# One transformer layer: two attentions, cross-attention and a gated feed-forward network

A Trainium2 kernel in Tile, and a series of changes to it. Each change is traced through the code, then its result is given.

The kernel computes one layer for 512 tokens of width 2048: two gated self-attentions, a cross-attention over 256 memory rows and a gated feed-forward network, with a normalisation after the two self-attentions together, after the cross-attention and after the feed-forward network. The float32 operands of the large products are each split on ScalarE and VectorE into a high and a low part, and `mm3` adds three matmuls per product into a PSUM bank. `Feed` streams the weights through `wst` with three slots for each of `raw`, `wh` and `wl`, while generators held in `Sides` are stepped between matmuls to interleave attention work. The gate and up products of each of the eleven feed-forward groups are built from seven half-size products, whose weight sums `Quarters` forms in slots of `rp` and splits into slots of `wst`. Tile inserts all the semaphores and gives each tile its slot at its first write, in code order within a tag.

## The inputs

The reference program's inputs, by name, type and shape:

~~~text
x: float32 [1, 512, 2048]
mem: float32 [1, 256, 2048]
rel_bias_table: float32 [32, 24]
w_in: float32 [1, 2048, 8448]
sinks: float32 [1, 16]
lambda_q1: float32 [1, 64]
lambda_k1: float32 [1, 64]
lambda_q2: float32 [1, 64]
lambda_k2: float32 [1, 64]
subln_w: float32 [1, 128]
w_branch_a: float32 [1, 1024, 2048]
w_branch_b: float32 [1, 1024, 2048]
w_o: float32 [1, 2048, 2048]
ln1_g: float32 [1, 2048]
ln1_b: float32 [1, 2048]
w_cq: float32 [1, 2048, 512]
w_mem_kv: float32 [1, 2048, 1024]
w_co: float32 [1, 512, 2048]
ln2_g: float32 [1, 2048]
ln2_b: float32 [1, 2048]
w_gate_up: float32 [1, 2048, 11264]
w_down: float32 [1, 5632, 2048]
ln3_g: float32 [1, 2048]
ln3_b: float32 [1, 2048]
~~~

## The kernel

This version passes the check below. Parts that the changes do not touch are left out, as marked.

~~~python
import math
from contextlib import ExitStack
import numpy as np
import concourse.bass as bass
import concourse.tile as tile
from concourse import mybir
from concourse.masks import make_identity
from concourse._compat import with_exitstack
F32 = mybir.dt.float32
F32R = mybir.dt.float32r
AF = mybir.ActivationFunctionType
ALU = mybir.AluOpType
AX = mybir.AxisListType
P = 128
S = 512
D = 2048
NT = S // P
KD = D // P
HA, HB, HC = 16, 8, 4
FF = 5632
MEM = 256
NB = 32
EPS = 1e-5
NEG = -1e30
ALPHA = 2.0 ** 0.25
LAM_INIT = 0.8 - 0.6 * math.exp(-0.0)
U = 640
G2 = 256
HALF = (slice(0, 64), slice(64, 128))
FF_BLOCKS = (5, 5, 1)
NF = FF // 512
HK = KD // 2
HT = S // 2
C_KV = 1024
C_QB, C_KB, C_VB, C_GA, C_GB = 1280, 2304, 3328, 4352, 6400
W_IN_BLOCKS = (
# ... lines 37 to 43 left out
QUARTERS = {"11": (0, 0), "12": (0, FF), "22": (D // 2, FF), "21": (D // 2, 0)}
W_GU_BLOCKS = [
# ... lines 46 to 48 left out
def _down_blocks():
    out, k = [], 0
    for n in FF_BLOCKS:
        out += [(k * 512, n * 512, c * 512, 512) for c in range(4)]
        k += n
    return out
W_DOWN_BLOCKS = _down_blocks()
# ... lines 56 to 70 left out
class Sides:
    def __init__(self):
        self.waiting, self.active, self.most = [], [], 2
    def add(self, gen):
        self.waiting.append(gen)
    def _refill(self):
        while self.waiting and len(self.active) < self.most:
            self.active.append([self.waiting.pop(0), 0.0, 0.0])
    def _step(self, a):
        try:
            a[1], a[2] = next(a[0]) or 0.0, 0.0
        except StopIteration:
            self.active.remove(a)
    def tick(self, us):
        self._refill()
        for a in self.active:
            a[2] += us
        for a in self.active:
            if a[2] >= a[1]:
                self._step(a)
                return True
        return False
    def drain(self):
        while self.waiting or self.active:
            if not self.tick(0.25):
                for a in self.active:
                    a[2] += 0.25
@with_exitstack
def layer_kernel(ctx, tc, x, xT, memT, table, onehot, w_in, sinks, lams, subw, w_a, w_b, w_o,
                 lns, lnT, w_cq, w_kv, w_co, w_gu, w_down, out):
    nc = tc.nc
    cp = ctx.enter_context(tc.tile_pool(name="const", bufs=1))
    sm = ctx.enter_context(tc.tile_pool(name="small", bufs=4))
    wst = ctx.enter_context(tc.tile_pool(name="wst", bufs=3))
    phase, side = (ctx.enter_context(ExitStack()) for _ in range(2))
    def open_pool(name, bufs, on, **kw):
        return on.enter_context(tc.tile_pool(name=name, bufs=bufs, reuse_waits="tile", **kw))
    quad = open_pool("quad", 8, phase)
    act = open_pool("act", 51, side)
    dr = ctx.enter_context(tc.tile_pool(name="dr", bufs=1, space=bass.MemoryType.DRAM))
    psp = ctx.enter_context(tc.tile_pool(name="psp", bufs=8, space=bass.MemoryType.PSUM))
    uid = [0]
    def nm(s):
        uid[0] += 1
        return f"{s}_{uid[0]}"
    def at(dt=F32, s="t", pool=None):
        pool = pool or act
        return pool.tile([P, 512], dt, tag=pool.name, name=nm(s))
    def bank(s="ps"):
        return psp.tile([P, 512], F32, tag="ps", name=nm(s))
    def small(n, s="s"):
        return sm.tile([P, n], F32, tag=f"{s}{n}", name=nm(s))
    def f32(ap):
        return ap.bitcast(F32)
    def split(h, l, src, scale=None):
        if scale is None:
            nc.scalar.copy(h, src)
            nc.vector.tensor_sub(l, src, f32(h))
        else:
            nc.scalar.mul(h, src, scale)
            nc.vector.scalar_tensor_tensor(l, src, scale, f32(h), ALU.mult, ALU.subtract)
    def dma(o, i):
        nc.sync.dma_start(o, i)
    def dma_aside(o, i):
        nc.gpsimd.dma_start(o, i)
    def bcast(dst, row):
        dma_aside(dst, row.partition_broadcast(P))
    sides = Sides()
    class Weight:
        def __init__(self, ap, blocks):
            self.ap, self.at, n = ap, {}, 0
            for key, k, g in blocks:
                self.at[key] = (n, k, g)
                n += k * g
        def chunks(self, key):
            off, k, g = self.at[key]
            kt, kc = k // P, 1024 // g
            v = self.ap[off : off + k * g].rearrange("(p k g) -> p k g", p=P, k=kt)
            return [(v[:, k0 : k0 + kc, :], kc, g) for k0 in range(0, kt, kc)]
    class Feed:
        def __init__(self, order):
            self.chunks = [c for w, key in order for c in w.chunks(key)]
            self.keys = [(w, key) for w, key in order for _ in w.chunks(key)]
            self.raw, self.parts = [], []
            self.used = 0
            self.into = {}
            self.limit = next(i for i, (w, _) in enumerate(self.keys) if w is W_dn)
        def load_to(self, n):
            n = min(n, self.limit)
            for src, kc, g in self.chunks[len(self.raw) : n]:
                t = wst.tile([P, 1024], F32, tag="raw", name=nm("raw"))
                v = t.rearrange("p (k g) -> p k g", k=kc)
                step = kc if self.raw else 1
                for k in range(0, kc, step):
                    dma(v[:, k : k + step, :], src[:, k : k + step, :])
                self.raw.append(t)
        def split_to(self, n):
            n = min(n, len(self.chunks), self.limit)
            self.load_to(n)
            while len(self.parts) < n:
                i = len(self.parts)
                _, kc, g = self.chunks[i]
                hl = self.into.get(i) or [
                    wst.tile([P, 1024], F32R, tag=s, name=nm(s)) for s in ("wh", "wl")
                ]
                step = 1024 if i else g
                for c in range(0, 1024, step):
                    split(*(t[:, c : c + step] for t in (*hl, self.raw[i])))
                self.raw[i] = None
                self.parts.append([t.rearrange("p (k g) -> p k g", k=kc) for t in hl])
        def next(self, w, key, ahead=2):
            i = self.used
            assert self.keys[i] == (w, key), (i, key, self.keys[i][1])
            self.used += 1
            self.split_to(i + 1 if i + 1 in self.into else i + 1 + ahead)
            self.load_to(len(self.parts) + 2)
            (h, l), self.parts[i] = self.parts[i], None
            return [(h[:, j, :], l[:, j, :]) for j in range(self.chunks[i][1])]
        def stream(self, w, key, ahead=2):
            k = 0
            for _ in w.chunks(key):
                for h, l in self.next(w, key, ahead):
                    yield k, h, l
                    k += 1
    def mm3(ps, ah, al, bh, bl, start, stop, **kw):
        us = bh.shape[-1] / 2400
        nc.tensor.matmul(ps, ah, bh, start=start, stop=False, **kw)
        sides.tick(us)
        nc.tensor.matmul(ps, ah, bl, start=False, stop=False, **kw)
        sides.tick(us)
        nc.tensor.matmul(ps, al, bh, start=False, stop=stop, **kw)
        sides.tick(us)
    def gemm_t(w, key, xs, before=None, ahead=2):
        ps = [bank() for _ in range(2)]
        last = len(xs) - 1
        for k, wh, wl in feed.stream(w, key, ahead):
            if before:
                before(k)
            xh, xl = xs[k]
            for i in range(2):
                c = slice(i * P, (i + 1) * P)
                mm3(ps[i], wh[:, c], wl[:, c], xh, xl, k == 0, k == last)
        return ps
    def gemm_n(w, key, xs, done, tail=1):
        ps = [bank() for _ in range(NT)]
        last = len(xs) - 1
        n = len(w.chunks(key))
        k0 = 0
        def part(t, k, wh, wl):
            c = slice(t * P, (t + 1) * P)
            mm3(ps[t], xs[k][0][:, c], xs[k][1][:, c], wh, wl, k == 0, k == last)
        for _ in range(n - tail):
            for wh, wl in feed.next(w, key):
                for t in range(NT):
                    part(t, k0, wh, wl)
                k0 += 1
        rest = [hl for i in range(tail) for hl in feed.next(w, key, 2 - i)]
        for t in range(NT):
            for i, (wh, wl) in enumerate(rest):
                part(t, k0 + i, wh, wl)
            done(t, ps[t])
    W_in = Weight(w_in, [(c, D, g) for c, g in W_IN_BLOCKS])
    W_a = Weight(w_a, [(i, 1024, G2) for i in range(8)])
# ... lines 234 to 239 left out
    def order():
        o = [(W_in, C_KV)] + [(W_in, G2 * i) for i in range(4)]
        for hp in range(4):
            if hp % 2 == 0:
                o.append((W_in, C_VB + 256 * hp))
            o += [(W_in, C_QB + G2 * h) for h in (2 * hp, 2 * hp + 1)]
        for c, w in ((C_GA, W_a), (C_GB, W_b)):
# ... lines 247 to 257 left out
    ident = cp.tile([P, P], F32, name="ident")
    make_identity(nc, ident)
    def new_quads(s):
        return [
            (quad.tile([P, 4, S], F32R, tag="quad", name=nm(s + "h")),
             quad.tile([P, 4, S], F32R, tag="quad", name=nm(s + "l")))
            for _ in range(4)
        ]
    def kslices(quads):
        return [(h[:, i, :], l[:, i, :]) for h, l in quads for i in range(4)]
    xs = kslices(new_quads("x"))
    xraw = []
    def x_load(n):
        while len(xraw) < min(n, KD):
            k = len(xraw)
            t = at(s="xraw")
            dma(t, xT[k * P : (k + 1) * P, :])
            xraw.append(t)
    def x_split(k):
        x_load(k + 6)
        if k < KD:
            split(*xs[k], xraw[k])
    x_load(1)
    feed.load_to(1)
# ... lines 282 to 285 left out
    tab = cp.tile([NB + 1, HA + HB], F32, name="tab")
    nc.vector.memset(tab[NB : NB + 1, :], NEG)
    dma_aside(tab[:NB, :], table)
    rv_d = dr.tile([HA + HB, U], F32, name="rv_d")
    rep_d = dr.tile([HA + HB, P, U], F32, name="rep_d")
    ohs = []
    for i, u0, un in ((0, 256, 384), (1, 0, 320), (1, 320, 320)):
        ohs.append(at(s="oh"))
        dma_aside(ohs[-1][: NB + 1, :un], onehot[:, i, u0 : u0 + un])
    def make_rows():
        yield 4.0
        for oh, n0, n, u0, un in ((ohs[0], 0, HA, 256, 384), (ohs[1], HA, HB, 0, 320),
                                  (ohs[2], HA, HB, 320, 320)):
            rp = bank("rp")
            nc.tensor.matmul(rp[:n, :un], tab[:, n0 : n0 + n], oh[: NB + 1, :un],
                             start=True, stop=True)
            rv = at(s="rv")
            nc.vector.tensor_copy(rv[:n, :un], rp[:n, :un])
            dma_aside(rv_d[n0 : n0 + n, u0 : u0 + un], rv[:n, :un])
            yield
        for h0, h1, u0 in ((0, 4, 256), (4, 16, 256), (16, 24, 0)):
            dma_aside(rep_d[h0:h1, :, u0:],
                      rv_d[h0:h1, u0:].unsqueeze(1).broadcast_to([h1 - h0, P, U - u0]))
    sides.add(make_rows())
    def toeplitz(dst, head, j0, n):
        base = rep_d[head, 0:1, 0:1]
        src = bass.AP(base.tensor, base.offset + 127 + j0, [[U - 1, P], [1, n]])
        dma_aside(dst, src)
    sink = cp.tile([P, HA], F32, name="sink")
    bcast(sink, sinks)
    lt = at(s="lt")[:, :256]
    bcast(lt, lams)
    sub_w = cp.tile([P, 1], F32, name="sub_w")
    dma_aside(sub_w, subw.rearrange("(p o) -> p o", o=1))
    ln_gb = cp.tile([P, 6, KD], F32, name="ln_gb")
    dma_aside(ln_gb, lnT)
    mhalf = cp.tile([P, 4], F32, name="mhalf")
    nc.vector.memset(mhalf, -0.5)
    ps = gemm_t(W_in, C_KV, xs, before=lambda k: x_split(k + 2))
    kd = [[at(F32R, "kd") for _ in range(2)] for _ in range(2)]
    kh, kl = at(F32R, "kh"), at(F32R, "kl")
    split(kh, kl, ps[0])
    for g in range(2):
        for half in (g, 1 - g):
            for i, part in enumerate((kh, kl)):
                dma_aside(kd[g][i][HALF[half], :], part[HALF[g], :])
    vat = at(s="vat")
    nc.scalar.copy(vat, ps[1])
    vd = [[at(F32R, "vd") for _ in range(2)] for _ in range(2)]
    def make_va():
        vp = bank("vp")
        for t in range(NT):
            nc.tensor.transpose(vp[:, t * P : (t + 1) * P], vat[:, t * P : (t + 1) * P], ident)
            yield
        v4 = vp.rearrange("p (k g d) -> p k g d", k=NT, g=2)
        for g in range(2):
            src = v4[:, :, g, :].unsqueeze(2).broadcast_to([P, NT, 2, 64])
            split(*(t.rearrange("p (k r d) -> p k r d", k=NT, r=2) for t in vd[g]), src)
    sides.add(make_va())
    def rsqrt(dst, src, scale):
        n = dst.shape[-1]
        t = small(4, "rs")
        nc.vector.tensor_scalar(t[:, :n], src, scale, EPS, ALU.mult, ALU.add)
        nc.gpsimd.tensor_tensor(dst, t[:, :n], mhalf[:, :n], ALU.pow)
    def stacked(ps):
        h, l = at(F32R, "qh"), at(F32R, "ql")
        split(h, l, ps, 0.125)
        q = [at(F32R, "q2") for _ in range(2)]
        for s in range(2):
            dma_aside(q[s][HALF[s], :], h[HALF[s], :])
            dma_aside(q[s][HALF[1 - s], :], l[HALF[s], :])
        return q
    def scores2(ps, q, k, kl):
        nc.tensor.matmul(ps, q, k, start=True, stop=False)
        yield
        nc.tensor.matmul(ps, q, kl, start=False, stop=True)
        yield
    def cols(i, n=1):
        return slice(i * P, (i + n) * P)
# ... lines 365 to 447 left out
    negsink = cp.tile([P, HA], F32, name="negsink")
# ... lines 449 to 451 left out
    lsum = cp.tile([P, 4], F32, name="lsum")
# ... lines 453 to 457 left out
    neglam = cp.tile([P, 1], F32, name="neglam")
# ... lines 459 to 464 left out
    def load_vb(half):
        vb = [at(s="vb") for _ in range(NT)]
        gemm_n(W_in, C_VB + 512 * half, xs, lambda t, ps: nc.scalar.copy(vb[t], ps))
        return vb
# ... lines 469 to 546 left out
    def gated(c0, w, srcs, first):
        hl = None
        for i in range(8):
            pg = gemm_t(W_in, c0 + G2 * i, xs)
            if hl is None:
                if first is None:
                    while any(o is None for o in srcs):
                        sides.tick(0.25)
                else:
                    sides.drain()
                hl = []
                for t in srcs:
                    hl.append((at(F32R, "oh"), at(F32R, "ol")))
                    split(*hl[-1], t)
            po = gemm_t(w, i, hl)
            for j in range(2):
                m = at(s="m")
                nc.scalar.activation(m, pg[j], AF.Sigmoid)
                nc.vector.tensor_mul(m, m, po[j])
                if first is None:
                    yield m
                else:
                    y = first[2 * i + j]
                    nc.vector.tensor_add(y, y, m)
# ... lines 571 to 574 left out
    for (h, l), m in zip(mix, mixed):
        split(h, l, m)
    class Norm:
        def __init__(self, i, z):
            self.i, self.z = i, z
            self.st = [cp.tile([P, 4, 6], F32, tag=f"st{t}", name=nm("st")) for t in range(NT)]
            self.rows, self.mv, self.scaled = {}, [None] * NT, set()
        def row(self, which, c, t=None):
            if (which, c) not in self.rows:
                t = at(s="lnrow") if t is None else t
                i = 2 * self.i + which
                bcast(t, lns[i : i + 1, c * 512 : (c + 1) * 512])
                self.rows[which, c] = t
            return self.rows[which, c]
        def stats(self, t, c):
            nc.vector.bn_stats(self.st[t][:, c, :], self.z[t][c])
        def moments(self, t):
            mv = sm.tile([P, 4], F32, tag=f"mv{t}", bufs=2, name=nm("mv"))
            nc.vector.bn_aggr(mv[:, 0:2], self.st[t].rearrange("p c s -> p (c s)"))
            neg = sm.tile([P, 1], F32, tag=f"neg{t}", bufs=2, name=nm("neg"))
            nc.vector.tensor_scalar_mul(neg, mv[:, 0:1], -1.0)
            rsqrt(mv[:, 2:3], mv[:, 1:2], 1.0)
            nc.gpsimd.tensor_mul(mv[:, 3:4], neg, mv[:, 2:3])
            self.mv[t] = mv
        def scale(self, t, c, into=None):
            if (t, c) in self.scaled:
                return
            self.scaled.add((t, c))
            old, mv = self.z[t][c], self.mv[t]
            z = self.z[t][c] = old if into is None else into
            nc.scalar.activation(z, old, AF.Identity, bias=mv[:, 3:4], scale=mv[:, 2:3])
            nc.vector.tensor_mul(z, z, self.row(0, c))
        def transposed(self, parts):
            b = ln_gb[:, 2 * self.i + 1, :]
            for k in range(KD):
                if k % 4 == 0:
                    for t in range(NT):
                        self.scale(t, k // 4)
                tp = bank("hT")
                for t in range(NT):
                    nc.tensor.transpose(tp[:, cols(t)], self.z[t][k // 4][:, cols(k % 4)], ident)
                    yield
                h, l = parts[k]
                nc.scalar.activation(h, tp, AF.Identity, bias=b[:, k : k + 1])
                nc.vector.scalar_tensor_tensor(l, tp, b[:, k : k + 1], f32(h), ALU.add,
                                               ALU.subtract)
        def add_bias(self):
            for c in range(4):
                for t in range(NT):
                    z = self.z[t][c]
                    nc.vector.tensor_add(z, z, self.row(1, c))
    side.close()
    act = open_pool("act1", 39, phase)
    zp = open_pool("zp", 16, side, side="right")
    z = [[None] * 4 for _ in range(NT)]
    for t in (2, 3, 0, 1):
        for c in range(4):
            z[t][c] = at(s="z", pool=zp)
    ln1 = Norm(0, z)
    for c in range(4):
        for t in range(NT):
            dma_aside(z[t][c], x[cols(t), c * 512 : (c + 1) * 512])
        ln1.row(0, c)
        def done(t, ps, c=c):
            nc.vector.scalar_tensor_tensor(z[t][c], z[t][c], ALPHA, ps, ALU.mult, ALU.add)
            ln1.stats(t, c)
            if c == 3:
                ln1.moments(t)
# ... lines 643 to 652 left out
    def mem_gemm(i):
        ps = [bank("kv") for _ in range(2)]
        for k, wh, wl in feed.stream(W_kv, i):
            for t in range(2):
                mm3(ps[t], ms[k][0][:, cols(t)], ms[k][1][:, cols(t)], wh, wl, k == 0,
                    k == KD - 1)
        return ps
# ... lines 660 to 665 left out
    def make_kc():
        yield 1.5
        for i in range(2):
            tp = bank("kT")
            for j in range(2):
                for t in range(2):
                    nc.tensor.transpose(tp[:, cols(2 * j + t)], km[t][:, cols(2 * i + j)], ident)
                    yield
            split(*kc[i], tp)
    sides.add(make_kc())
    pcT = [None] * HC
    def attn_c(h, qt):
# ... lines 678 to 680 left out
        for t2 in range(2):
            s_ps = bank("sc")
            for t in range(2):
                q = [part[:, cols(2 * t2 + t)] for part in qt]
                for i, (a, b) in enumerate(((0, 0), (0, 1), (1, 0))):
                    nc.tensor.matmul(s_ps[:, t * MEM : (t + 1) * MEM], q[a], kh[b],
                                     start=i == 0, stop=i == 2)
                    yield
            m, ssum, r = small(2, "mc"), small(2, "sc"), small(2, "rc")
            s3 = s_ps.rearrange("p (t k) -> p t k", t=2)
            nc.vector.tensor_reduce(m, s3, axis=AX.X, op=ALU.max, negate=True)
            p = at(s="pc")
            p3 = p.rearrange("p (t k) -> p t k", t=2)
            for t in range(2):
                nc.scalar.activation(p3[:, t, :], s3[:, t, :], AF.Exp, bias=m[:, t : t + 1],
                                     accum_out=ssum[:, t : t + 1])
            nc.vector.reciprocal(r, ssum)
            for t in range(2):
                nc.vector.tensor_scalar_mul(p3[:, t, :], p3[:, t, :], r[:, t : t + 1])
            ps_.append(p3)
        yield 3.0
        for t2 in range(2):
# ... lines 703 to 708 left out
            for kb in range(2):
                split(*(part[:, cols(2 * t2, 2)] for part in pTs[kb]), tp[:, cols(2 * kb, 2)])
        pcT[h] = pTs
    for qi in range(2):
        ps = gemm_t(W_cq, qi, h1s)
        for j in range(2):
            qt = at(F32R, "qh"), at(F32R, "ql")
            split(*qt, ps[j], 128.0 ** -0.5)
            sides.add(attn_c(2 * qi + j, qt))
    vc = []
    for ps in mem_gemm(1):
        vc.append((at(F32R, "vch"), at(F32R, "vcl")))
        split(*vc[-1], ps)
    sides.drain()
    oc = []
    for h in range(HC):
        o_ps = bank("oc")
        for kb in range(2):
            mm3(o_ps, *(part[:, cols(h)] for part in vc[kb]), *pcT[h][kb], kb == 0, kb == 1)
        oc.append(o_ps)
    ln1.add_bias()
    phase.close()
    rp = open_pool("rp", 11, phase)
    gp = open_pool("gp", 6, phase)
    sps = [open_pool("sp", 1, phase)]
    def rt(s):
        return rp.tile([P, 1024], F32, tag="rp", name=nm(s))
    def st(s, dt=F32R, kind=None):
        if kind is None:
            kind = "FFBBBBRRFFFFRR"[st.n % 14]
            st.n += 1
        return sps[kind == "B"].tile([P, 2048], dt, tag=kind, bufs={"F": 6, "R": 5, "B": 4}[kind],
                                     name=nm(s))
    st.n = 0
    tiles = [st("oc", kind="F").rearrange("p (h q) -> p h q", h=HC) for _ in range(2)]
    for h in range(HC):
        hl = [t[:, h, :] for t in tiles]
        split(*hl, oc[h])
        oc[h] = hl
    def z_tiles():
        both = [[rt("z") for _ in range(2)] for _ in range(NT)]
        return [[both[t][c % 2][:, (c // 2) * 512 : (c // 2) * 512 + 512] for c in range(4)]
                for t in range(NT)]
    class Quarters:
        ORDER = ("11", "t1", "t2", "22", "t3", "21", "t4")
        FIRST = ("11", "21", "t1", "t2", "22", "t3", "t4")
        NEED = {"11": 0, "12": 1, "22": 2, "21": 5}
        EARLY = {"11": 0, "12": 0, "22": 4, "21": 5}
        def __init__(self):
            self.loads = [(28 * g + 4 * (self.NEED if g else self.EARLY)[q] + c, g, q, c)
                          for g in range(NF) for q in self.NEED for c in range(4)]
            self.raw, self.parts, self.made, self.loaded = {}, [], 0, 0
        def src(self, g, q, c):
            i = 16 * g + 4 * list(QUARTERS).index(q) + c
            return w_gu[i * P * 1024 : (i + 1) * P * 1024].rearrange("(p f) -> p f", p=P)
        def load_to(self, n):
            while self.loaded < len(self.loads) and self.loads[self.loaded][0] < n:
                _, g, q, c = self.loads[self.loaded]
                if q == "22" and c < 3:
                    t = wst.tile([P, 1024], F32, tag="raw", name=nm("raw"))
                else:
                    t = rt("r" + q)
                self.raw[g, q, c] = t
                dma(t, self.src(g, q, c))
                if g == 0 and q == "12":
                    self.add(t, "22", c)
                self.loaded += 1
        def add(self, t, q, c):
            nc.gpsimd.dma_start(t, self.src(0, q, c), accum_op=ALU.add)
        def make_to(self, n):
            while self.made < min(n, 28 * NF):
                g, i = divmod(self.made, 28)
                op, c = (self.ORDER if g else self.FIRST)[i // 4], i % 4
                self.load_to(self.made + 1)
                r = {q: self.raw.get((g, q, c)) for q in QUARTERS}
                src = r[{"t1": "11", "t2": "11", "t3": "12", "t4": "21"}.get(op, op)]
                if op == "21" and g == 0:
                    src = wst.tile([P, 1024], F32, tag="raw", name=nm("raw"))
                    dma(src, self.src(g, op, c))
                elif op == "t1" and g:
                    nc.vector.tensor_add(src, src, r["12"])
                elif op == "t2":
                    if g:
                        nc.vector.tensor_add(r["12"], r["12"], r["22"])
                    nc.vector.tensor_add(src, src, r["22"])
                elif op == "t4":
                    nc.vector.tensor_add(src, src, r["11"])
                hl = [wst.tile([P, 1024], F32R, tag=s, name=nm(s)) for s in ("wh", "wl")]
                split(*hl, src)
                if g == 0 and op == "11":
                    self.add(src, "12", c)
                self.parts.append(hl)
                self.made += 1
        def next(self, n):
            self.make_to(n + 3)
            self.load_to(n + 10)
            p, self.parts[n] = self.parts[n], None
            return p
    quarters = Quarters()
    quarters.load_to(4)
    raws = {s: st("raw", F32, "R") for s in ("s1", "a11", "a12", "a21", "a22")}
    ops = {s: st(s, kind="F") for s in ("a11h", "a11l", "a12h", "a12l", "s1h", "s1l")}
    def rows(t, c):
        return t[:, c * 512 : c * 512 + 512]
    def op_split(op, c, raw=None):
        for s in (op + "h", op + "l"):
            if s not in ops:
                ops[s] = st(s, kind="B" if op in ("s2n", "s4") else "R")
        split(rows(ops[op + "h"], c), rows(ops[op + "l"], c), rows(raws[raw or op], c))
    def op_sum(dst, a, b, c, neg=False):
        o, a, b = (rows(raws[s], c) for s in (dst, a, b))
        if neg:
            nc.vector.scalar_tensor_tensor(o, a, -1.0, b, ALU.mult, ALU.subtract)
        else:
            nc.vector.tensor_sub(o, a, b)
    ln2 = Norm(1, z)
    g_col, b_col = (ln_gb[:, 2 + i, :] for i in range(2))
    z_d = [[dr.tile([P, 512], F32, name=nm("z_d")) for _ in range(4)] for _ in range(NT)]
    def normed(t, c, aside=False):
        mv, r = ln2.mv[t], z[t][c]
        if aside:
            nc.scalar.activation(r, r, AF.Identity, bias=mv[:, 3:4], scale=mv[:, 2:3])
        else:
            nc.vector.tensor_scalar(r, r, mv[:, 2:3], mv[:, 3:4], ALU.mult, ALU.add)
        dma_aside(z_d[t][c], r)
    def transposed(half, k0, dst, c):
        tp = bank("hT")
        for i in range(2):
            for t in range(2):
                k = k0 + i
                nc.tensor.transpose(tp[:, cols(2 * i + t)],
                                    z[2 * half + t][k // 4][:, cols(k % 4)], ident)
        o = rows(raws[dst], c)
        for i in range(2):
            q, k = slice(i * 256, i * 256 + 256), k0 + i
            nc.scalar.activation(o[:, q], tp[:, q], AF.Identity, bias=b_col[:, k : k + 1],
                                 scale=g_col[:, k : k + 1])
    def first_half(c):
        op = ("a11", "a12")[c // 4]
        transposed(0, 2 * c, op, c % 4)
        op_split(op, c % 4)
    def second_half(c):
        transposed(1, HK + 2 * c, "a22", c)
        transposed(1, 2 * c, "a21", c)
        op_sum("s1", "a22", "a21", c)
        op_split("s1", c)
    def s3_s2n(c):
        op_sum("a21", "a11", "a21", c)
        op_sum("a11", "a11", "s1", c, True)
        op_split("s2n", c, "a11")
    def s4(c):
        op_sum("a12", "a11", "a12", c, True)
        op_split("s4", c, "a12")
    after = [[] for _ in range(28)]
    for c in range(4):
        for n, f in enumerate((second_half, s3_s2n, s4, lambda c: op_split("s3", c, "a21"),
                               lambda c: op_split("a22", c))):
            after[4 * n + 4 + c].append(lambda f=f, c=c: f(c))
    after[0] = [lambda: first_half(2), lambda: first_half(3),
                lambda: (normed(0, 2), normed(1, 2))]
    after[1] = [lambda: first_half(4), lambda: first_half(5),
                lambda: (normed(0, 3), normed(1, 3))]
    after[2] = [lambda: first_half(6), lambda: first_half(7),
                lambda: (normed(2, 2), normed(3, 2))]
    after[3] = [lambda: (normed(2, 0), normed(3, 0)), lambda: (normed(2, 1), normed(3, 1))]
    after[5].insert(0, lambda: (normed(2, 3), normed(3, 3)))
    PE_order = tc.manual_schedule(engines={mybir.EngineType.PE})
    in_order = tc.manual_schedule(engines={mybir.EngineType.DVE, mybir.EngineType.Activation})
    for c in range(4):
        if c == 3:
            PE_order.__enter__()
            in_order.__enter__()
        def done(t, ps, c=c):
            if c == 3 and t == 1:
                normed(0, 0, True)
                normed(0, 1, True)
            if c == 3 and t == 2:
                first_half(0)
            nc.vector.scalar_tensor_tensor(z[t][c], z[t][c], ALPHA, ps, ALU.mult, ALU.add)
            ln2.stats(t, c)
            if c == 3:
                ln2.moments(t)
            if c == 3 and t == 0:
                quarters.make_to(1)
            if c == 3 and t == 1:
                normed(1, 0)
                normed(1, 1)
            if c == 3 and t == 2:
                first_half(1)
        gemm_n(W_co, c, oc, done, tail=2)
    acts_d = [dr.tile([NT, P, 512], F32, name=nm("acts_d")) for _ in range(NF)]
    OPS = {"11": "a11", "t1": "s1", "t2": "s2n", "22": "s4", "t3": "s3", "21": "a12", "t4": "a22"}
    def seven(g):
        acc = {}
        made = {}
        def product(n, op, s, first, last):
            if s not in acc:
                acc[s] = [bank(s) for _ in range(2)]
            sh, sl = (ops[OPS[op] + i].rearrange("p (k q) -> p k q", k=HK) for i in "hl")
            for c in range(4):
                h, l = quarters.next(28 * g + 4 * n + c)
                for j in range(2):
                    k = 2 * c + j
                    for t in range(2):
                        mm3(acc[s][t], sh[:, k, cols(t)], sl[:, k, cols(t)],
                            h[:, j * 512 : j * 512 + 512], l[:, j * 512 : j * 512 + 512],
                            first and k == 0, last and k == HK - 1, skip_group_check=True)
                if g == 0:
                    for f in after[4 * n + c]:
                        f()
                    if (n, c) == (1, 3):
                        side.close()
                        sps.append(open_pool("sp2", 1, side, side="right"))
        def each(f):
            out = [at(s="g", pool=gp) for _ in range(2)]
            for t in range(2):
                f(t, out[t])
            return out
        def do(n, op):
            if op == "11":
                product(n, op, "x", True, False)
                x = acc["x"]
                made["p1"] = each(lambda t, o: nc.scalar.copy(o, x[t]))
            elif op == "t1":
                product(n, op, "w", True, False)
                w, p1 = acc["w"], made["p1"]
                made["w1"] = each(lambda t, o: nc.vector.tensor_add(o, w[t], p1[t]))
            elif op == "t2":
                product(n, op, "y", True, False)
                y, p1 = acc["y"], made["p1"]
                made["u2"] = each(lambda t, o: nc.vector.tensor_add(o, y[t], p1[t]))
            elif op == "22":
                product(n, op, "w", False, True)
                w, u2 = acc["w"], made["u2"]
                for t in range(2):
                    nc.vector.scalar_tensor_tensor(u2[t], w[t], -1.0, u2[t], ALU.mult,
                                                   ALU.subtract)
                    if "act" in made:
                        up(t)
            elif op == "t3":
                product(n, op, "y", False, False)
                y, w1 = acc["y"], made["w1"]
                for t in range(2):
                    nc.vector.scalar_tensor_tensor(w1[t], y[t], -1.0, w1[t], ALU.mult,
                                                   ALU.subtract)
            elif op == "21":
                product(n, op, "x", False, True)
                made["act"] = acc["x"]
                for t in range(2):
                    nc.scalar.activation(acc["x"][t], acc["x"][t], AF.Silu)
                    if "u2" in made:
                        up(t)
            else:
                product(n, op, "y", False, True)
                y, p1, w1 = acc["y"], made["p1"], made["w1"]
# ... lines 964 to 968 left out
        def up(t):
            u2 = made["u2"]
            nc.vector.tensor_mul(u2[t], u2[t], made["act"][t])
            dma_aside(acts_d[g][t], u2[t])
# ... lines 973 to 996 left out
        def __init__(self, g0, n, on=None):
            self.g0, self.n, self.on = g0, 4 * n, on
        def __len__(self):
            return self.n
        def __getitem__(self, k):
            if self.on:
                self.on(k)
            while hid[self.g0 + k // 4][k % 4] is None:
                sides.tick(0.25)
            return hid[self.g0 + k // 4][k % 4]
# ... lines 1007 to 1021 left out
    for bi, (rows, g0, n) in enumerate(blocks[:-1]):
# ... lines 1023 to 1025 left out
        for c in range(4):
            asked = set()
            def on(k, c=c, bi=bi, n=n, asked=asked):
                if bi == 0 and c == 3 and k % 4 == 0 and 4 <= k <= 4 * (n - 2):
                    if k not in asked:
                        asked.add(k)
                        sides.add(hidden(n + 1 + k // 4))
                if bi == 1 and c == 1 and k == 0 and k not in asked:
                    asked.add(k)
                    sides.add(hidden(NF - 1))
            def done(t, ps, c=c, first=bi == 0):
                if first:
                    for i, f in enumerate((nc.vector.tensor_mul, nc.vector.tensor_add)):
                        f(z[t][c], z[t][c], ln2.row(i, c, at(s="lnrow", pool=gp)
                                                    if t == 0 else None))
                    nc.vector.scalar_tensor_tensor(z[t][c], z[t][c], ALPHA, ps, ALU.mult,
                                                   ALU.add)
                else:
                    nc.vector.tensor_add(z[t][c], z[t][c], ps)
# ... lines 1045 to 1056 left out
    def finish(t, c):
        ln3.scale(t, c)
        eng = nc.gpsimd if t < NT - 1 or c % 2 == 0 else nc.vector
        eng.tensor_add(z[t][c], z[t][c], ln3.row(1, c))
        dma(out[cols(t), c * 512 : (c + 1) * 512], z[t][c])
# ... lines 1062 to 1075 left out
def _blocks(w, blocks):
    parts = []
    for r, k, c, g in blocks:
        b = w[r : r + k, c : c + g].reshape(k // P, P, g).transpose(1, 0, 2)
        parts.append(b.reshape(-1))
    return np.ascontiguousarray(np.concatenate(parts))
def kernel(**inputs):
    import concourse.bacc as bacc
    from concourse.bass_utils import run_bass_kernel_spmd
    a = {k: np.asarray(v) for k, v in inputs.items()}
    w_in = a["w_in"][0].copy()
    qk = w_in[:, C_QB:C_VB].reshape(D, 2, HB, P)
# ... lines 1088 to 1104 left out
        "lns": lns,
        "lnT": lns.reshape(6, KD, P).transpose(2, 0, 1),
        "w_cq": _blocks(a["w_cq"][0], [(0, D, G2 * i, G2) for i in range(2)]),
        "w_kv": _blocks(a["w_mem_kv"][0], [(0, D, 512 * i, 512) for i in range(2)]),
        "w_co": _blocks(a["w_co"][0], [(0, 512, 512 * i, 512) for i in range(4)]),
        "w_gu": _blocks(a["w_gate_up"][0], W_GU_BLOCKS),
        "w_down": _blocks(a["w_down"][0], W_DOWN_BLOCKS),
    }
    nc = bacc.Bacc("TRN2", target_bir_lowering=False, num_devices=1,
                   dynamic_dma_scratch_size=8192)
    arrays, args = {}, []
    for name, v in given.items():
        v = np.ascontiguousarray(v)
        arrays[f"in_{name}"] = v
        args.append(nc.dram_tensor(f"in_{name}", v.shape, mybir.dt.from_np(v.dtype),
                                   kind="ExternalInput").ap())
    out = nc.dram_tensor("out", (S, D), F32, kind="ExternalOutput").ap()
    with tile.TileContext(nc) as tc:
        layer_kernel(tc, *args, out)
# ... lines 1124 to 1126 left out
~~~

## The check

Each version is built for the chip and then run in the instruction-level simulator with its race detector on. The run must end, and the outputs must be finite and agree with the reference within bounds. A version can fail by a data race (a PSUM bank conflict among them), a semaphore race, a deadlock, NaN or inf, wrong values, a read of memory that it has not written, or a refusal by the build. The simulator fills memory that was never written with NaN and refuses most reads of bytes that still belong to an earlier tile. Tile gives a tile its slot at its first write; tiles of one tag take their slots in the order in which the code first writes them, while other ready work may be reordered; a deadlock over slots is found when the kernel is built.

## Change 1, to the kernel above

~~~diff
--- before.py
+++ after.py
@@ -304,8 +304,8 @@
             dma_aside(rv_d[n0 : n0 + n, u0 : u0 + un], rv[:n, :un])
             yield
         for h0, h1, u0 in ((0, 4, 256), (4, 16, 256), (16, 24, 0)):
-            dma_aside(rep_d[h0:h1, :, u0:],
-                      rv_d[h0:h1, u0:].unsqueeze(1).broadcast_to([h1 - h0, P, U - u0]))
+            dma(rep_d[h0:h1, :, u0:],
+                rv_d[h0:h1, u0:].unsqueeze(1).broadcast_to([h1 - h0, P, U - u0]))
     sides.add(make_rows())
     def toeplitz(dst, head, j0, n):
         base = rep_d[head, 0:1, 0:1]
@@ -313,7 +313,7 @@
         dma_aside(dst, src)
     sink = cp.tile([P, HA], F32, name="sink")
     bcast(sink, sinks)
-    lt = at(s="lt")[:, :256]
+    lt = cp.tile([P, 256], F32, name="lt")
     bcast(lt, lams)
     sub_w = cp.tile([P, 1], F32, name="sub_w")
     dma_aside(sub_w, subw.rearrange("(p o) -> p o", o=1))
@@ -589,9 +589,9 @@
         def stats(self, t, c):
             nc.vector.bn_stats(self.st[t][:, c, :], self.z[t][c])
         def moments(self, t):
-            mv = sm.tile([P, 4], F32, tag=f"mv{t}", bufs=2, name=nm("mv"))
+            mv = small(4, f"mv{t}")
             nc.vector.bn_aggr(mv[:, 0:2], self.st[t].rearrange("p c s -> p (c s)"))
-            neg = sm.tile([P, 1], F32, tag=f"neg{t}", bufs=2, name=nm("neg"))
+            neg = small(1, f"neg{t}")
             nc.vector.tensor_scalar_mul(neg, mv[:, 0:1], -1.0)
             rsqrt(mv[:, 2:3], mv[:, 1:2], 1.0)
             nc.gpsimd.tensor_mul(mv[:, 3:4], neg, mv[:, 2:3])
@@ -1111,7 +1111,7 @@
         "w_down": _blocks(a["w_down"][0], W_DOWN_BLOCKS),
     }
     nc = bacc.Bacc("TRN2", target_bir_lowering=False, num_devices=1,
-                   dynamic_dma_scratch_size=8192)
+                   dynamic_dma_scratch_size=4096)
     arrays, args = {}, []
     for name, v in given.items():
         v = np.ascontiguousarray(v)
~~~

The change issues the `rep_d` broadcasts through `dma` instead of `dma_aside`, makes `lt` a const tile, takes `mv` and `neg` from `small` with four buffers, and halves `dynamic_dma_scratch_size` to 4096. Two things are to be checked: whether the DMAs left on `nc.gpsimd` can all get their descriptors through the smaller scratch, and whether the larger `const` and `small` pools fit in SBUF in every phase.

The printed `dma_aside` calls that remain, and the accumulating DMAs of `Quarters.add`, move at most 128 partition rows each; `dma_aside(ln_gb, lnT)` has no more than 128 × 6 = 768 runs. The Trainium skill, page "DMA: Bandwidth & Descriptors", lays the read and the write descriptors over 16 partitions each in 16-byte entries, so a scratch of 4096 bytes per partition holds 16 × 4096 / 16 = 4096 descriptors of each kind, for all 16 engines together. The DMA engines do not wait on semaphores, so posted descriptors drain and room comes back. As a total, 768 fits in 4096.

`lt` adds 256 × 4 = 1024 bytes per partition to `const`. The tags of `mv` and `neg` are eight, each going from two buffers to four; a tile is padded to 32 bytes, which makes 8 × 2 × 32 = 512 bytes more in `small`. Both pools stay open for the whole kernel, and the scratch is carved out of each partition too (the Trainium skill, page "SBUF — State Buffer"). Every phase pays 1536 bytes and regains 4096, so each pool that fitted still fits.

Verdict: it passes the check.

Result: the version passed the check.

## Change 2, on top of change 1

~~~diff
--- before.py
+++ after.py
@@ -589,9 +589,9 @@
         def stats(self, t, c):
             nc.vector.bn_stats(self.st[t][:, c, :], self.z[t][c])
         def moments(self, t):
-            mv = small(4, f"mv{t}")
+            mv = sm.tile([P, 4], F32, tag=f"mv{t}", bufs=2, name=nm("mv"))
             nc.vector.bn_aggr(mv[:, 0:2], self.st[t].rearrange("p c s -> p (c s)"))
-            neg = small(1, f"neg{t}")
+            neg = sm.tile([P, 1], F32, tag=f"neg{t}", bufs=2, name=nm("neg"))
             nc.vector.tensor_scalar_mul(neg, mv[:, 0:1], -1.0)
             rsqrt(mv[:, 2:3], mv[:, 1:2], 1.0)
             nc.gpsimd.tensor_mul(mv[:, 3:4], neg, mv[:, 2:3])
~~~

The change returns `mv` and `neg` in `Norm.moments` from the four-buffer `small` helper to tiles of `sm` with `bufs=2`, leaving the rest of the code as it was. Two things are to be checked: whether the last reader of a norm's `mv` comes before the first write of the tile that takes its slot, and whether each `neg` is read by `nc.gpsimd.tensor_mul` before its slot is rewritten.

Each norm writes one `mv{t}` tile per `t`: first `ln1`, then `ln2`, then `ln3`. With `bufs=2` the first two get slots of their own and the third takes the slot of `ln1`. The tile of `ln1` is read by `nc.scalar.activation(z, old, AF.Identity, bias=mv[:, 3:4], scale=mv[:, 2:3])` in `scale`, which `self.scaled` lets run once for each of the 4 × 4 pairs `(t, c)`. Those calls make the `z` to which `ln1.add_bias()` adds, and that line stands before the `W_co` loop with `ln2.moments(t)`. A slot's next first write waits for all accessors of the old tile, and here they all stand earlier in the code, so no read is lost and no circle forms.

`neg` is written by `tensor_scalar_mul` and read by `nc.gpsimd.tensor_mul(mv[:, 3:4], neg, mv[:, 2:3])` in the same call of `moments`. Its slot comes round again two norms later, and that write waits for this read. The eight tags also shrink by two 32-byte buffers each, so `small` takes 512 bytes less.

Verdict: it passes the check.

Result: the version passed the check.

## Change 3, to the kernel above

~~~diff
--- before.py
+++ after.py
@@ -795,8 +795,8 @@
                     nc.vector.tensor_add(src, src, r["11"])
                 hl = [wst.tile([P, 1024], F32R, tag=s, name=nm(s)) for s in ("wh", "wl")]
                 split(*hl, src)
-                if g == 0 and op == "11":
-                    self.add(src, "12", c)
+                if g == 0 and op in ("11", "t1"):
+                    self.add(src, {"11": "12", "t1": "22"}[op], c)
                 self.parts.append(hl)
                 self.made += 1
         def next(self, n):
@@ -829,7 +829,7 @@
         if aside:
             nc.scalar.activation(r, r, AF.Identity, bias=mv[:, 3:4], scale=mv[:, 2:3])
         else:
-            nc.vector.tensor_scalar(r, r, mv[:, 2:3], mv[:, 3:4], ALU.mult, ALU.add)
+            nc.vector.tensor_scalar(r, r, mv[:, 0:1], mv[:, 2:3], ALU.subtract, ALU.mult)
         dma_aside(z_d[t][c], r)
     def transposed(half, k0, dst, c):
         tp = bank("hT")
~~~

The change issues an accumulating DMA of quarter `22` into `src` after the `t1` split of group 0, and has `normed` subtract the mean and multiply by `mv[:, 2:3]` on VectorE. Two things are to be checked: whether `src` contains quarter `22` exactly once when `t2` is split in group 0, and whether columns 0 and 2 of `mv` give the value that `bias` and `scale` gave.

In group 0, `t1` and `t2` both take `src` from `r["11"]`. After the `11` split an accumulating DMA adds quarter `12`, so `t1` splits 11 + 12. The new branch then adds `22` to the same tile, which makes 11 + 12 + 22.

For `t2` the line `nc.vector.tensor_add(src, src, r["22"])` stands outside its `if g:` and runs for `g == 0` too. It touches the same `src`, so it is ordered after the DMA, and the split gets 11 + 12 + 2 × 22. Groups with `g > 0` form 11 + 12 + 22. The doubled tile also enters `t4` through `nc.vector.tensor_add(src, src, r["11"])`. Both products accumulate in `y`, and `u2` carries the error into `acts_d[0]`, 512 of the 5632 hidden columns.

`bn_aggr` leaves the mean in column 0 of `mv`, column 2 is (variance + `EPS`) to the power −0.5, and column 3 is minus the mean times column 2. So (r − mean) × column 2 equals r × column 2 + column 3, and `normed` is right. The output is wrong through quarter `22` alone.

Verdict: it gives wrong values.

Result: the version gave wrong values.

~~~text
output 0 (1, 512, 2048): relative error 3.711e-01 (under 2e-2 is asked for); farthest at (0, 396, 1007): -78.99202728271484 for -20.978103637695312
~~~

## Change 4, on top of change 1

~~~diff
--- before.py
+++ after.py
@@ -304,8 +304,8 @@
             dma_aside(rv_d[n0 : n0 + n, u0 : u0 + un], rv[:n, :un])
             yield
         for h0, h1, u0 in ((0, 4, 256), (4, 16, 256), (16, 24, 0)):
-            dma(rep_d[h0:h1, :, u0:],
-                rv_d[h0:h1, u0:].unsqueeze(1).broadcast_to([h1 - h0, P, U - u0]))
+            dma_aside(rep_d[h0:h1, :, u0:],
+                      rv_d[h0:h1, u0:].unsqueeze(1).broadcast_to([h1 - h0, P, U - u0]))
     sides.add(make_rows())
     def toeplitz(dst, head, j0, n):
         base = rep_d[head, 0:1, 0:1]
@@ -313,7 +313,7 @@
         dma_aside(dst, src)
     sink = cp.tile([P, HA], F32, name="sink")
     bcast(sink, sinks)
-    lt = cp.tile([P, 256], F32, name="lt")
+    lt = at(s="lt")[:, :256]
     bcast(lt, lams)
     sub_w = cp.tile([P, 1], F32, name="sub_w")
     dma_aside(sub_w, subw.rearrange("(p o) -> p o", o=1))
~~~

The change puts the `rep_d` broadcasts back on `dma_aside` and `lt` back in a slot of `act`, while `dynamic_dma_scratch_size` stays at 4096 and `moments` keeps using `small`. Two things are to be checked: whether the descriptors of the `rep_d` broadcasts on `nc.gpsimd` fit through the 4096-byte scratch, and whether `lt` is read for the last time before its `act` slot is needed again.

The three `rep_d` broadcasts copy 4 × 128 = 512 rows, 12 × 128 = 1536 rows and 8 × 128 = 1024 rows, each row one contiguous run of 384 or 640 floats. By the Trainium skill, page "DMA: Bandwidth & Descriptors", the read and the write descriptors cover 16 partitions each and a descriptor is 16 bytes, so 4096 bytes of scratch give 4096 entries of each kind, for all 16 engines together. The largest broadcast needs 1536 and a completion entry for each of at most 16 engines, 1552 in all. The engines drain what is posted without waiting on semaphores, so room for the next DMA returns.

`lt` is again one tile of `act`, which has 51 slots. Up to `vd` the printed code asks that tag for 16 `xraw`, 3 `oh`, 3 `rv`, `lt`, 4 `kd`, `kh`, `kl`, `vat` and 4 `vd`: 34 tiles, so none of these needs its slot. A later tile that takes it waits for all accessors of `lt`. The line now reads as in the passing kernel printed above, and the remaining differences from that kernel, in `moments` and the scratch, ask `act` for nothing.

Verdict: it passes the check.

Result: the version passed the check.

## Change 5, on top of change 1

~~~diff
--- before.py
+++ after.py
@@ -725,26 +725,20 @@
         o_ps = bank("oc")
         for kb in range(2):
             mm3(o_ps, *(part[:, cols(h)] for part in vc[kb]), *pcT[h][kb], kb == 0, kb == 1)
-        oc.append(o_ps)
+        oc.append((at(F32R, "och"), at(F32R, "ocl")))
+        split(*oc[h], o_ps)
     ln1.add_bias()
     phase.close()
     rp = open_pool("rp", 11, phase)
     gp = open_pool("gp", 6, phase)
-    sps = [open_pool("sp", 1, phase)]
+    sps = [open_pool("sp", 11, phase)]
     def rt(s):
         return rp.tile([P, 1024], F32, tag="rp", name=nm(s))
-    def st(s, dt=F32R, kind=None):
-        if kind is None:
-            kind = "FFBBBBRRFFFFRR"[st.n % 14]
-            st.n += 1
-        return sps[kind == "B"].tile([P, 2048], dt, tag=kind, bufs={"F": 6, "R": 5, "B": 4}[kind],
-                                     name=nm(s))
+    def st(s, dt=F32R):
+        sp = sps[st.n % 14 // 11]
+        st.n += 1
+        return sp.tile([P, 2048], dt, tag=sp.name, name=nm(s))
     st.n = 0
-    tiles = [st("oc", kind="F").rearrange("p (h q) -> p h q", h=HC) for _ in range(2)]
-    for h in range(HC):
-        hl = [t[:, h, :] for t in tiles]
-        split(*hl, oc[h])
-        oc[h] = hl
     def z_tiles():
         both = [[rt("z") for _ in range(2)] for _ in range(NT)]
         return [[both[t][c % 2][:, (c // 2) * 512 : (c // 2) * 512 + 512] for c in range(4)]
@@ -753,10 +747,9 @@
         ORDER = ("11", "t1", "t2", "22", "t3", "21", "t4")
         FIRST = ("11", "21", "t1", "t2", "22", "t3", "t4")
         NEED = {"11": 0, "12": 1, "22": 2, "21": 5}
-        EARLY = {"11": 0, "12": 0, "22": 4, "21": 5}
         def __init__(self):
-            self.loads = [(28 * g + 4 * (self.NEED if g else self.EARLY)[q] + c, g, q, c)
-                          for g in range(NF) for q in self.NEED for c in range(4)]
+            self.loads = [(28 * g + 4 * (n if g or q == "21" else 0) + c, g, q, c)
+                          for g in range(NF) for q, n in self.NEED.items() for c in range(4)]
             self.raw, self.parts, self.made, self.loaded = {}, [], 0, 0
         def src(self, g, q, c):
             i = 16 * g + 4 * list(QUARTERS).index(q) + c
@@ -806,17 +799,15 @@
             return p
     quarters = Quarters()
     quarters.load_to(4)
-    raws = {s: st("raw", F32, "R") for s in ("s1", "a11", "a12", "a21", "a22")}
-    ops = {s: st(s, kind="F") for s in ("a11h", "a11l", "a12h", "a12l", "s1h", "s1l")}
-    def rows(t, c):
-        return t[:, c * 512 : c * 512 + 512]
+    ops = {s: st(s) for s in ("a11h", "a11l", "s3l", "s1l", "s1h", "s2nl", "s4l", "a12h", "a12l",
+                              "s3h", "a22l")}
+    def part(s, c):
+        return ops[s][:, c * 512 : c * 512 + 512]
     def op_split(op, c, raw=None):
-        for s in (op + "h", op + "l"):
-            if s not in ops:
-                ops[s] = st(s, kind="B" if op in ("s2n", "s4") else "R")
-        split(rows(ops[op + "h"], c), rows(ops[op + "l"], c), rows(raws[raw or op], c))
+        h, l = part(op + "h", c), part(op + "l", c)
+        split(h, l, f32(l if raw is None else raw))
     def op_sum(dst, a, b, c, neg=False):
-        o, a, b = (rows(raws[s], c) for s in (dst, a, b))
+        o, a, b = (f32(part(s, c)) for s in (dst, a, b))
         if neg:
             nc.vector.scalar_tensor_tensor(o, a, -1.0, b, ALU.mult, ALU.subtract)
         else:
@@ -838,32 +829,31 @@
                 k = k0 + i
                 nc.tensor.transpose(tp[:, cols(2 * i + t)],
                                     z[2 * half + t][k // 4][:, cols(k % 4)], ident)
-        o = rows(raws[dst], c)
+        o = f32(part(dst, c))
         for i in range(2):
             q, k = slice(i * 256, i * 256 + 256), k0 + i
             nc.scalar.activation(o[:, q], tp[:, q], AF.Identity, bias=b_col[:, k : k + 1],
                                  scale=g_col[:, k : k + 1])
     def first_half(c):
-        op = ("a11", "a12")[c // 4]
-        transposed(0, 2 * c, op, c % 4)
-        op_split(op, c % 4)
+        if c < 4:
+            transposed(0, 2 * c, "s3l", c)
+            op_split("a11", c, part("s3l", c))
+        else:
+            transposed(0, 2 * c, "s4l", c - 4)
+            op_split("a12", c - 4, part("s4l", c - 4))
     def second_half(c):
-        transposed(1, HK + 2 * c, "a22", c)
-        transposed(1, 2 * c, "a21", c)
-        op_sum("s1", "a22", "a21", c)
+        transposed(1, HK + 2 * c, "a22l", c)
+        transposed(1, 2 * c, "s3h", c)
+        op_sum("s1l", "a22l", "s3h", c)
+        op_sum("s2nl", "s3l", "s1l", c, True)
         op_split("s1", c)
-    def s3_s2n(c):
-        op_sum("a21", "a11", "a21", c)
-        op_sum("a11", "a11", "s1", c, True)
-        op_split("s2n", c, "a11")
-    def s4(c):
-        op_sum("a12", "a11", "a12", c, True)
-        op_split("s4", c, "a12")
     after = [[] for _ in range(28)]
     for c in range(4):
-        for n, f in enumerate((second_half, s3_s2n, s4, lambda c: op_split("s3", c, "a21"),
-                               lambda c: op_split("a22", c))):
-            after[4 * n + 4 + c].append(lambda f=f, c=c: f(c))
+        after[4 + c] = [lambda c=c: second_half(c)]
+        after[8 + c] = [lambda c=c: (op_sum("s4l", "s2nl", "s4l", c, True), op_split("s2n", c))]
+        after[12 + c] = [lambda c=c: op_split("s4", c)]
+        after[16 + c] = [lambda c=c: (op_sum("s3l", "s3l", "s3h", c), op_split("s3", c))]
+        after[20 + c] = [lambda c=c: op_split("a22", c)]
     after[0] = [lambda: first_half(2), lambda: first_half(3),
                 lambda: (normed(0, 2), normed(1, 2))]
     after[1] = [lambda: first_half(4), lambda: first_half(5),
@@ -918,7 +908,9 @@
                         f()
                     if (n, c) == (1, 3):
                         side.close()
-                        sps.append(open_pool("sp2", 1, side, side="right"))
+                        sps.append(open_pool("sp2", 3, side, side="right"))
+                        for s_ in ("s2nh", "s4h", "a22h"):
+                            ops[s_] = st(s_)
         def each(f):
             out = [at(s="g", pool=gp) for _ in range(2)]
             for t in range(2):
~~~

The change splits each `o_ps` into `och` and `ocl` tiles of `act`, drops the `raws` tiles so that operands are built in place in `sp` and `sp2`, and loads group 0's `22` quarters earlier. Two things are to be checked: whether `och` and `ocl` keep their bytes until the `W_co` products read them, and whether `wst`'s `raw` slots come free for group 0's `21` tiles in write order.

`och` and `ocl` are tiles of `act1`, and `phase.close()` comes before `gemm_n(W_co, c, oc, done, tail=2)` reads them. A tile's release depends on all its accessors, those matmuls included, so later tiles on these bytes wait and the bytes last.

Group 0's `11`, `12` and `22` now all have load keys 0 to 3, so `quarters.load_to(4)` loads all three. The `22` tiles with `c < 3` take `raw` of `wst`: three of three slots. The last `W_kv` chunk left four of the eight `W_co` chunks loaded; the first `W_co` call of `next` asks for the fifth, which waits for a `raw` slot. A `22` tile is last read by its split, piece 16 or later in `FIRST`, which writes `wh`. That `wh` comes after the fifth chunk's `wh` in write order, and the chunk's split needs its `raw` tile. The circle is closed.

The `21` tiles that want `raw` stand further back still. In `rp`, four `r11`, four `r12`, one `r22` and two `r21` fill all 11 slots, and the third `r21` waits behind the same splits.

Verdict: it deadlocks.

Result: the version deadlocked.

~~~text
DeadlockException: Deadlock detected!
Tile r21_1986_10910 (needed by I-10911, InstDMACopy from kernel.py::133) is waiting for a slot of tag 'rp' of pool 'rp' (bufs=11); all of that tag's slots are held by r11_1821_10078, r11_1822_10080, r11_1823_10082, r11_1824_10084, r12_1825_10086, r12_1826_10089, r12_1827_10092, r12_1828_10095, r21_1976_10860, r21_1983_10889, r22_1832_10104.
Tile raw_1870_10149 (needed by I-10150, InstDMACopy from kernel.py::133) is waiting for a slot of tag 'raw' of pool 'wst' (bufs=3); all of that tag's slots are held by raw_1829_10098, raw_1830_10100, raw_1831_10102.
If the tiles on a line above must be live at the same time, raise bufs= for their tag or give some of them another tag.
  line 1114, in kernel: with tile.TileContext(nc) as tc:
~~~

## Change 6, to the kernel above

~~~diff
--- before.py
+++ after.py
@@ -726,7 +726,6 @@
         for kb in range(2):
             mm3(o_ps, *(part[:, cols(h)] for part in vc[kb]), *pcT[h][kb], kb == 0, kb == 1)
         oc.append(o_ps)
-    ln1.add_bias()
     phase.close()
     rp = open_pool("rp", 11, phase)
     gp = open_pool("gp", 6, phase)
@@ -790,7 +789,7 @@
                 elif op == "t2":
                     if g:
                         nc.vector.tensor_add(r["12"], r["12"], r["22"])
-                    nc.vector.tensor_add(src, src, r["22"])
+                        nc.vector.tensor_add(src, src, r["22"])
                 elif op == "t4":
                     nc.vector.tensor_add(src, src, r["11"])
                 hl = [wst.tile([P, 1024], F32R, tag=s, name=nm(s)) for s in ("wh", "wl")]
~~~

The change removes the call `ln1.add_bias()` and moves the addition of `r["22"]` into `src` for `t2` under `if g:`, so that group 0 skips it. Two things are to be checked: whether `z` contains the bias row of `ln1` when `done` multiplies it by `ALPHA`, and whether `src` contains quarter `22` when `t2` of group 0 is split.

`done` of the `W_co` loop computes `z[t][c]` × `ALPHA` + `ps`. `scale` left in `z` the normalised value times `row(0, c)`; `row(1, c)` was added by the removed call. `transposed` does add a bias, but only to `h` and `l` as it copies `tp` out, so `z` enters the sum without its bias row. The residual is off by `ALPHA` times the bias of `ln1`, which the inputs supply. This fault is met first, because `z` is finished before any piece of `t2` is made.

The second fault holds for any bias. In group 0, `src` for `t2` is `r["11"]`, which holds quarter `11` plus the `12` added by DMA after the `11` split. The DMA that adds `22` in `load_to` goes into the `12` tile, not this one. With the last add under `if g:`, the `t2` split gets 11 + 12, the same weights as `t1`, where 11 + 12 + 22 is required. `t4` adds the same tile to `21` and lacks `22` as well. `y` is wrong for 512 hidden columns, and every output column sums over them.

Verdict: it gives wrong values.

Result: the version gave wrong values.

~~~text
output 0 (1, 512, 2048): relative error 3.356e-01 (under 2e-2 is asked for); farthest at (0, 460, 720): 51.261924743652344 for 3.4001173973083496
~~~

## Change 7, on top of change 1

~~~diff
--- before.py
+++ after.py
@@ -730,17 +730,15 @@
     phase.close()
     rp = open_pool("rp", 11, phase)
     gp = open_pool("gp", 6, phase)
-    sps = [open_pool("sp", 1, phase)]
+    sps = [open_pool("sp", 11, phase)]
     def rt(s):
         return rp.tile([P, 1024], F32, tag="rp", name=nm(s))
-    def st(s, dt=F32R, kind=None):
-        if kind is None:
-            kind = "FFBBBBRRFFFFRR"[st.n % 14]
-            st.n += 1
-        return sps[kind == "B"].tile([P, 2048], dt, tag=kind, bufs={"F": 6, "R": 5, "B": 4}[kind],
-                                     name=nm(s))
+    def st(s, dt=F32R):
+        sp = sps[st.n % 14 // 11]
+        st.n += 1
+        return sp.tile([P, 2048], dt, tag=sp.name, name=nm(s))
     st.n = 0
-    tiles = [st("oc", kind="F").rearrange("p (h q) -> p h q", h=HC) for _ in range(2)]
+    tiles = [sps[0].tile([P, 4, 512], F32R, tag="sp", name=nm("oc")) for _ in range(2)]
     for h in range(HC):
         hl = [t[:, h, :] for t in tiles]
         split(*hl, oc[h])
@@ -753,10 +751,9 @@
         ORDER = ("11", "t1", "t2", "22", "t3", "21", "t4")
         FIRST = ("11", "21", "t1", "t2", "22", "t3", "t4")
         NEED = {"11": 0, "12": 1, "22": 2, "21": 5}
-        EARLY = {"11": 0, "12": 0, "22": 4, "21": 5}
         def __init__(self):
-            self.loads = [(28 * g + 4 * (self.NEED if g else self.EARLY)[q] + c, g, q, c)
-                          for g in range(NF) for q in self.NEED for c in range(4)]
+            self.loads = [(28 * g + 4 * (n if g or q == "21" else 0) + c, g, q, c)
+                          for g in range(NF) for q, n in self.NEED.items() for c in range(4)]
             self.raw, self.parts, self.made, self.loaded = {}, [], 0, 0
         def src(self, g, q, c):
             i = 16 * g + 4 * list(QUARTERS).index(q) + c
@@ -806,17 +803,15 @@
             return p
     quarters = Quarters()
     quarters.load_to(4)
-    raws = {s: st("raw", F32, "R") for s in ("s1", "a11", "a12", "a21", "a22")}
-    ops = {s: st(s, kind="F") for s in ("a11h", "a11l", "a12h", "a12l", "s1h", "s1l")}
-    def rows(t, c):
-        return t[:, c * 512 : c * 512 + 512]
+    ops = {s: st(s) for s in ("a11h", "a11l", "s3l", "s1l", "s1h", "s2nl", "s4l", "a12h", "a12l",
+                              "s3h", "a22l")}
+    def part(s, c):
+        return ops[s][:, c * 512 : c * 512 + 512]
     def op_split(op, c, raw=None):
-        for s in (op + "h", op + "l"):
-            if s not in ops:
-                ops[s] = st(s, kind="B" if op in ("s2n", "s4") else "R")
-        split(rows(ops[op + "h"], c), rows(ops[op + "l"], c), rows(raws[raw or op], c))
+        h, l = part(op + "h", c), part(op + "l", c)
+        split(h, l, f32(l if raw is None else raw))
     def op_sum(dst, a, b, c, neg=False):
-        o, a, b = (rows(raws[s], c) for s in (dst, a, b))
+        o, a, b = (f32(part(s, c)) for s in (dst, a, b))
         if neg:
             nc.vector.scalar_tensor_tensor(o, a, -1.0, b, ALU.mult, ALU.subtract)
         else:
@@ -838,32 +833,31 @@
                 k = k0 + i
                 nc.tensor.transpose(tp[:, cols(2 * i + t)],
                                     z[2 * half + t][k // 4][:, cols(k % 4)], ident)
-        o = rows(raws[dst], c)
+        o = f32(part(dst, c))
         for i in range(2):
             q, k = slice(i * 256, i * 256 + 256), k0 + i
             nc.scalar.activation(o[:, q], tp[:, q], AF.Identity, bias=b_col[:, k : k + 1],
                                  scale=g_col[:, k : k + 1])
     def first_half(c):
-        op = ("a11", "a12")[c // 4]
-        transposed(0, 2 * c, op, c % 4)
-        op_split(op, c % 4)
+        if c < 4:
+            transposed(0, 2 * c, "s3l", c)
+            op_split("a11", c, part("s3l", c))
+        else:
+            transposed(0, 2 * c, "s4l", c - 4)
+            op_split("a12", c - 4, part("s4l", c - 4))
     def second_half(c):
-        transposed(1, HK + 2 * c, "a22", c)
-        transposed(1, 2 * c, "a21", c)
-        op_sum("s1", "a22", "a21", c)
+        transposed(1, HK + 2 * c, "a22l", c)
+        transposed(1, 2 * c, "s3h", c)
+        op_sum("s1l", "a22l", "s3h", c)
+        op_sum("s2nl", "s3l", "s1l", c, True)
         op_split("s1", c)
-    def s3_s2n(c):
-        op_sum("a21", "a11", "a21", c)
-        op_sum("a11", "a11", "s1", c, True)
-        op_split("s2n", c, "a11")
-    def s4(c):
-        op_sum("a12", "a11", "a12", c, True)
-        op_split("s4", c, "a12")
     after = [[] for _ in range(28)]
     for c in range(4):
-        for n, f in enumerate((second_half, s3_s2n, s4, lambda c: op_split("s3", c, "a21"),
-                               lambda c: op_split("a22", c))):
-            after[4 * n + 4 + c].append(lambda f=f, c=c: f(c))
+        after[4 + c] = [lambda c=c: second_half(c)]
+        after[8 + c] = [lambda c=c: (op_sum("s4l", "s2nl", "s4l", c, True), op_split("s2n", c))]
+        after[12 + c] = [lambda c=c: op_split("s4", c)]
+        after[16 + c] = [lambda c=c: (op_sum("s3l", "s3l", "s3h", c), op_split("s3", c))]
+        after[20 + c] = [lambda c=c: op_split("a22", c)]
     after[0] = [lambda: first_half(2), lambda: first_half(3),
                 lambda: (normed(0, 2), normed(1, 2))]
     after[1] = [lambda: first_half(4), lambda: first_half(5),
@@ -918,7 +912,9 @@
                         f()
                     if (n, c) == (1, 3):
                         side.close()
-                        sps.append(open_pool("sp2", 1, side, side="right"))
+                        sps.append(open_pool("sp2", 3, side, side="right"))
+                        for s_ in ("s2nh", "s4h", "a22h"):
+                            ops[s_] = st(s_)
         def each(f):
             out = [at(s="g", pool=gp) for _ in range(2)]
             for t in range(2):
~~~

The change replaces the `raws` tiles and the `F`, `R` and `B` tags with operands built in place in `sp` and `sp2`, and loads group 0's `22` quarters earlier. Two things are to be checked: whether the two `oc` tiles and eleven operands can share eleven `sp` slots in write order, and whether `wst`'s `raw` slots come free for group 0's `21` tiles before anything depends on them.

The first writes of tag `sp` are the two `oc` tiles, then `s3l`, `a11h`, `a11l`, then `s4l`, `a12h`, `a12l`, then `a22l`, `s3h`, `s1l` in `second_half(0)`: 11 tiles for 11 slots. `s2nl` and `s1h` follow and take the `oc` slots, which the last `W_co` matmul frees; `second_half` runs only in `after[4]` to `after[7]`, behind that loop. This place holds.

`quarters.load_to(4)` now meets keys 0 to 3 for `11`, `12` and also `22`. The three `22` tiles with `c < 3` take the three `raw` slots of `wst`, ahead in write order of every `raw` tile that the `W_co` loop asks for. `W_co` has eight chunks, of which four are loaded after the last `W_kv` call of `next`; the fifth, asked for in the first `W_co` call, finds no `raw` slot. The slots open only after `22` is split, from piece 16 of `FIRST`. That split needs a `wh` tile, ordered after the fifth chunk's `wh`, which cannot be written without its `raw` tile.

So the circle closes even before group 0's `21` tiles ask for `raw`. `rp` stops too: 4 `r11`, 4 `r12`, 1 `r22` and 2 `r21` are 11, and a third `r21` waits.

Verdict: it deadlocks.

Result: the version deadlocked.

~~~text
DeadlockException: Deadlock detected!
Tile r21_1980_10904 (needed by I-10905, InstDMACopy from kernel.py::133) is waiting for a slot of tag 'rp' of pool 'rp' (bufs=11); all of that tag's slots are held by r11_1815_10072, r11_1816_10074, r11_1817_10076, r11_1818_10078, r12_1819_10080, r12_1820_10083, r12_1821_10086, r12_1822_10089, r21_1970_10854, r21_1977_10883, r22_1826_10098.
Tile raw_1864_10143 (needed by I-10144, InstDMACopy from kernel.py::133) is waiting for a slot of tag 'raw' of pool 'wst' (bufs=3); all of that tag's slots are held by raw_1823_10092, raw_1824_10094, raw_1825_10096.
If the tiles on a line above must be live at the same time, raise bufs= for their tag or give some of them another tag.
  line 1118, in kernel: with tile.TileContext(nc) as tc:
~~~
